# A change to a kernel

A Trainium2 kernel in raw Bass. Each change is traced through the code before it is run; then its result is given, and at the end why.

## The inputs

From the reference program:

~~~python
D_MODEL = 1024
BATCH = 1
SEQ = 1024
DEPTH = 1
DEC_BATCH = 1
DEC_SEQ = 32
PAST_LEN = 128
CHUNK = 64
D_POOL = 512
N_POOL_GROUPS = 4
POOL_GROUP = D_POOL // N_POOL_GROUPS
POOL_WINDOWS = (2, 4, 8, 16)
POOL_HIST = max(POOL_WINDOWS) - 1
D_CONV = 512
CONV_WIDTH = 31
CONV_HIST = CONV_WIDTH - 1
N_EXPERT_GROUPS = 4
EXPERTS_PER_GROUP = 8
TOP_K_INNER = 2
D_EXPERT = 256
IN_COLS = D_POOL + 2 * D_CONV + 2 * D_MODEL
RMS_EPS = 1e-6
LN_EPS = 1e-5
kernel_name = "gated_pool_conformer_hiermoe_stream"
_drawn_inputs = setup_inputs
def setup_inputs(seed: int = 0) -> dict:
    key = jax.random.key(seed)
    ks = jax.random.split(key, 24)
    n = lambda k, s, sc: jax.random.normal(k, s, jnp.float32) * sc
    G, E, F = N_EXPERT_GROUPS, EXPERTS_PER_GROUP, D_EXPERT
    return {
        'x_prompt': n(ks[0], (BATCH, SEQ, D_MODEL), 1.0),
        'x_sample': n(ks[1], (DEC_BATCH, DEC_SEQ, D_MODEL), 1.0),
        'state_pool': n(ks[2], (DEPTH, DEC_BATCH, POOL_HIST, D_POOL), 1.0),
        'state_conv': n(ks[3], (DEPTH, DEC_BATCH, CONV_HIST, D_CONV), 0.5),
        'g_mix': 1.0 + n(ks[4], (DEPTH, D_MODEL), 0.05),
        'w_in': n(ks[5], (DEPTH, D_MODEL, IN_COLS), D_MODEL ** -0.5),
        'w_pool_grp': n(ks[6], (DEPTH, N_POOL_GROUPS, POOL_GROUP, POOL_GROUP), POOL_GROUP ** -0.5),
        'pool_scale': 1.0 + n(ks[7], (DEPTH, D_POOL), 0.1),
        'w_pool_out': n(ks[8], (DEPTH, D_POOL, D_MODEL), D_POOL ** -0.5),
        'w_dw': n(ks[9], (DEPTH, CONV_WIDTH, D_CONV), CONV_WIDTH ** -0.5),
        'b_dw': n(ks[10], (DEPTH, D_CONV), 0.02),
        'ln_g': 1.0 + n(ks[11], (DEPTH, D_CONV), 0.05),
        'ln_b': n(ks[12], (DEPTH, D_CONV), 0.02),
        'w_conv_out': n(ks[13], (DEPTH, D_CONV, D_MODEL), D_CONV ** -0.5),
        'w_out': n(ks[14], (DEPTH, D_MODEL, D_MODEL), D_MODEL ** -0.5),
        'g_ffn': 1.0 + n(ks[15], (DEPTH, D_MODEL), 0.05),
        'w_rg': n(ks[16], (DEPTH, D_MODEL, G), D_MODEL ** -0.5),
        'b_rg': n(ks[17], (DEPTH, G), 0.01),
        'w_re': n(ks[18], (DEPTH, D_MODEL, G * E), D_MODEL ** -0.5),
        'b_re': n(ks[19], (DEPTH, G * E), 0.01),
        'w_gate': n(ks[20], (DEPTH, G, E, D_MODEL, F), D_MODEL ** -0.5),
        'w_up': n(ks[21], (DEPTH, G, E, D_MODEL, F), D_MODEL ** -0.5),
        'w_down': n(ks[22], (DEPTH, G, E, F, D_MODEL), F ** -0.5),
        'g_final': 1.0 + n(ks[23], (D_MODEL,), 0.05),
    }
def setup_inputs(seed=0):
    import zlib
    import numpy as np
    out = dict(_drawn_inputs(seed))
    spreads = {}
    factors = {'ln_b': 4.574, 'b_re': 3.455, 'b_rg': 5.94}
    for name, (base, spread) in spreads.items():
        noise = np.random.default_rng([zlib.crc32(name.encode()), seed]).standard_normal(out[name].shape)
        drawn = base * np.exp(spread * noise) if base else spread * noise
        out[name] = __import__('jax').numpy.asarray(drawn.astype(out[name].dtype))
    for name, factor in factors.items():
        out[name] = (out[name] * factor).astype(out[name].dtype)
    return out
~~~

## The kernel

This version passes the check below. Parts that the changes do not touch are left out, as marked.

~~~python
from contextlib import ExitStack
import concourse.bass as bass
from concourse import mybir
ACT = mybir.ActivationFunctionType
ALU = mybir.AluOpType
AX = mybir.AxisListType
F32 = mybir.dt.float32
F32R = mybir.dt.float32r
BF16 = mybir.dt.bfloat16
U32 = mybir.dt.uint32
I32 = mybir.dt.int32
P = 128
D = 1024
KD = D // P
# ... lines 15 to 17 left out
T = SEQ + DEC
# ... lines 19 to 21 left out
CH = T // 3
CHUNKS = 3
D_POOL = 512
D_CONV = 512
GR = D_POOL // P
PH = 15
CW = 31
HIST = CW - 1
UW = PH + SEQ + PH + DEC
VW = HIST + SEQ + HIST + DEC
CWID = SEQ + HIST + DEC
G = 4
E = 8
GE = G * E
F = 256
KF = F // P
NR = G + GE
CAP = 104
# ... lines 40 to 47 stand in the diff
EARLY = 6
BATCHES = ((0, EARLY), (EARLY, TILES))
WIDE = max(b - a for a, b in BATCHES)
RMS_EPS = 1e-6
LN_EPS = 1e-5
def build(nc, I, O):
    with ExitStack() as ctx:
        def sem(name):
            return ctx.enter_context(nc.semaphore(name))
        cursor = [16512]
        def region(nbytes):
            o = cursor[0]
            cursor[0] += (nbytes + 31) // 32 * 32
            assert cursor[0] <= 229344, cursor
            return o
        def at(name, shape, dt, offset):
            return nc.alloc_sbuf_tensor_at(name, shape, dt, offset=offset)
        def small(name, shape, dt=F32):
# ... lines 66 to 73 left out
        r_yp = region(2 * GR * T * 4)
        r_w = region(6 * KD * P * 4)
        r_s = region(2 * T * 4)
# ... lines 77 to 86 left out
        xs = at("xs", [P, XS, D], F32, r_yp)
        xn = at("xn", [P, XN, D], F32, r_yp + XS * D * 4)
        g_mix_b = at("g_mix_b", [P, D], F32, r_yp + (XS + XN) * D * 4)
        squares = at("squares", [P, D], F32, r_s)
        first_root = at("first_root", [P, 1], F32, r_s + 2 * D * 4)
        r_x = r_m + 30304
        W_AT = [(r_w + s * 4096, r_w + 12288 + s * 4096) for s in range(3)] + [(r_x, r_s + 4096)]
        w_raw = [at(f"w_raw{s}", [P, KD, P], F32, a) for s, (a, b) in enumerate(W_AT)]
        w_lo = [at(f"w_lo{s}", [P, KD, P], F32R, a) for s, (a, b) in enumerate(W_AT)]
        w_hi = [at(f"w_hi{s}", [P, KD, P], F32R, b) for s, (a, b) in enumerate(W_AT)]
# ... lines 97 to 103 left out
        assert 2 * UW * 4 <= 8704 and r_win + 8704 + T * 4 <= r_x
        d_hi = at("d_hi", [P, GR, T], F32R, r_yp)
        d_lo = at("d_lo", [P, GR, T], F32R, r_yp + GR * T * 4)
        y_hi = at("y_hi", [P, GR, T], F32R, r_yp)
        y_lo = at("y_lo", [P, GR, T], F32R, r_yp + GR * T * 4)
# ... lines 109 to 112 left out
        S = at("S", [P, 2, T], F32, r_s)
# ... lines 114 to 116 left out
        ln_pairs = at("ln_pairs", [P, 2, 2, LN_W], F32, r_s)
        ln_total = at("ln_total", [P, 2, LN_W], F32, r_s + 16 * LN_W)
        assert 24 * LN_W <= 2 * T * 4
        xr = at("xr", [P, 2, 512], F32, r_s)
        WO_AT = [[r_yp + q * 2 * T * 4 for q in range(4)], [r_uv + q * 8192 for q in range(4)]]
        wo_raw = [[at(f"wo_raw{h}{q}", [P, 2, 512], F32, o) for q, o in enumerate(WO_AT[h])] for h in range(2)]
        wo_lo = [[at(f"wo_lo{h}{q}", [P, 2, 512], F32R, o) for q, o in enumerate(WO_AT[h])] for h in range(2)]
        wo_hi = [[at(f"wo_hi{h}{q}", [P, 2, 512], F32R, o + 4096) for q, o in enumerate(WO_AT[h])] for h in range(2)]
        Gc = [at(f"Gc{j}", [P, T], F32, r_yp + (2 + j) * T * 4) for j in range(6)] + [S[:, 0, :], S[:, 1, :]]
# ... lines 126 to 136 left out
        h2 = at("h2", [P, 2, D], F32, r_w)
        h2T = at("h2T", [P, 2, KD, P], F32, r_w + 8192)
        g_ffn_b = at("g_ffn_b", [P, D], F32, r_w + 16384)
        w_r = at("w_r", [P, KD, NR], F32, r_w + 20480)
        b_r = at("b_r", [P, NR], F32, r_w + 21632)
        L = at("L", [P, TILES, NR], F32, r_w + 21792)
        squares2 = at("squares2", [P, D], F32, r_s + 4096)
# ... lines 144 to 168 left out
        assert cur[0] <= r_wo + 4096
        N9 = [P, TILES]
        nmax = const("nmax", [P, 1], start=r_s + 8192)
        np_f = const("np_f", [P, 1])
        swap = const("swap", N9)
        assert cur[0] <= r_s + 8448
        tg = const("tg", [P, WIDE, G], start=r_w + 23104)
        gm = const("gm", [P, WIDE])
        best = const("best", [P, TILES, E])
        at_best = const("at_best", [P, TILES, E], U32)
        pair = const("pair", [P, 2, WIDE])
        g_col = const("g_col", [P, KD])
        assert cur[0] <= r_w + 24576
        Ek = const("Ek", [P, 2, TILES, GE], start=r_yp + 28320)
        A = const("A", [P, TILES, GE], BF16)
        tmp = const("tmp", [P, 2, WIDE, GE])
        assert cur[0] <= r_yp + 32768
        slot_f = const("slot_f", [P, CAP], start=r_yp + 32768)
        rank = const("rank", [P, 2, TILES])
        gmax = const("gmax", N9)
        dg = const("dg", [P, TILES, G])
        zsum = const("zsum", N9)
        ex = const("ex", N9)
        den = const("den", N9)
        ge8 = const("ge8", [P, PASSES - 1])
        assert cur[0] <= r_yp + 33792
        slot_rows = const("slot_rows", [P, 2, TILES, 2, GE], BF16, start=r_uv + 32768)
        assert cur[0] <= r_yp
        w_off = [r_yp, r_h, r_h + 24576, r_uv]
        wgu = [at(f"wgu{u}", [P, 2, KD, F], F32, w_off[u]) for u in range(WB)]
# ... lines 199 to 210 stand in the diff
        act_out = at("act_out", [P, F], F32, r_w + 1024)
        AT_hi = at("AT_hi", [P, KF, P], F32R, r_w + 2048)
        AT_lo = at("AT_lo", [P, KF, P], F32R, r_w + 3072)
        end_AT = [at("end_AT_hi", [P, KF, P], F32R, r_h + 57344), at("end_AT_lo", [P, KF, P], F32R, r_h + 58368)]
        wdn_hi = [at("wdn_hi0", [P, D], F32R, r_w + 20480), at("wdn_hi1", [P, D], F32R, r_w + 12288)]
        end_hi = [at(f"end_hi{c}", [P, D], F32R, r_h + 49152 + c * 4096) for c in range(KF)]
        wdn_lo = [at(f"wdn_lo{u}", [P, KF, D], F32R, w_off[u] + 16384) for u in range(WB)]
        FIRST_AT = [r_yp + t * 4096 for t in range(4)] + [r_h + t * 4096 for t in range(4)] + [r_yp + 16384]
        SECOND_AT = [r_uv + t * 4096 for t in range(TILES - 1)] + [r_w + 4096]
        yy = [[at(f"yy{k}{t}", [P, D], F32, (FIRST_AT, SECOND_AT)[k][t]) for t in range(TILES)] for k in range(2)]
        wts = const("wts", [P, TILES, 2], start=r_h + 65536)
        g_idx = const("g_idx", [P, GE])
        wrap = const("wrap", [P, GE])
        found = const("found", [P, GE])
        s_idx = const("s_idx", [P, GE])
        g_now = const("g_now", [P, 4], U32)
        s_now = const("s_now", [P, WB], U32)
        np_i = const("np_i", [P, 2], I32)
        share = const("share", [P, TILES, 2])
        assert cur[0] <= r_m
        g_fin_b = at("g_fin_b", [P, D], F32, r_h + 61440)
        sq3 = at("sq3", [P, 2, D], F32, r_s)
        half_sums = at("half_sums", [P, 2], F32, r_s + 8192)
# ... lines 234 to 237 left out
        ps = ctx.enter_context(nc.psum_tensor("ps", [P, 8, 512], F32))
# ... lines 239 to 269 left out
        s_tail = sem("s_tail")
# ... lines 271 to 324 left out
        s_tx = sem("s_tx")
        s_xtA = sem("s_xtA")
        s_xtD = sem("s_xtD")
# ... lines 328 to 331 left out
        s_dnhi = sem("s_dnhi")
        s_dnlo = sem("s_dnlo")
        s_down = sem("s_down")
        s_yA = sem("s_yA")
        s_yD = sem("s_yD")
# ... lines 337 to 355 left out
        s_ys = [sem(f"s_ys{u}") for u in range(WB)]
# ... lines 357 to 363 left out
        def wait(eng, s, v):
            if not isinstance(v, int) or v > 0:
                eng.wait_ge(s, v)
# ... lines 367 to 388 left out
        def first(it):
            return isinstance(it, int) and it == 0
        def last(i, u):
            return isinstance(i, int) and i == GE // WB - 1 and u == WB - 1
        def ending(i, u):
            return isinstance(i, int) and i == GE // WB - 1 and u >= WB - 2
# ... lines 395 to 418 left out
        AT_PANEL = {p: m for m, p in enumerate(PANELS)}
# ... lines 420 to 428 left out
        EV_A = {p: i + 1 for i, p in enumerate(ev_A)}
        EV_D = {p: i + 1 for i, p in enumerate(ev_D)}
# ... lines 431 to 452 left out
        LAST_CO = NPAN - 1
        w_po_v = I["w_pool_out"][0].rearrange("(k p) m -> p k m", p=P)
        w_co_v = I["w_conv_out"][0].rearrange("(k p) m -> p k m", p=P)
        w_out_v = I["w_out"][0].rearrange("(k p) m -> p k m", p=P)
        M_TILES = [(0, 2), (2, 5), (5, TILES - 1)]
        def by_tile(j, a, b):
            return M[:, j, a * P:b * P].rearrange("p (t c) -> p t c", c=P)
        def m_ready(t):
            return KD - 1 + next(c + 1 for c in range(CHUNKS) if t < M_TILES[c][1] or c == CHUNKS - 1)
        TAIL = [8, 1, 3, 5, 0, 2, 4, 6, 7]
        SECOND_ORDER = [8, 1, 3, 0, 5, 2, 4, 6, 7]
        LN_PIECES = [(a, min(LN_W, CWID - a)) for a in range(0, CWID, LN_W)]
        END = TAIL[-1]
        ADDED = [t for t in TAIL[:-1] if t not in SUMMED]
        FIRST_ADDS = ADDED + [END]
        LEFT, RIGHT = slice(0, 512), slice(512, 1024)
        def total(t, n):
            return ps[:, t:t + 2, :].rearrange("p h d -> p (h d)") if t in SUMMED else x1[0:n, t, :]
# ... lines 471 to 477 stand in the diff
        RANK_BANK = (7, 3)
        FIND_BANK, FIND_AGAIN = 2, 4
        @block.sync
        def _(sp):
            def panel_load(m):
                s, K = slot_of(m), depth(m)
                if m > FIRST:
                    sp.wait_ge(s_mm, mm_count(slot_before(m), 2))
                sp.dma_start(w_raw[s][:, 0:K], panel_source(m)).then_inc(s_w[s], 16)
            def wo_load(h, q):
                sp.dma_start(wo_raw[h][q][:], w_out_v[:, 2 * q:2 * q + 2, h * 512:(h + 1) * 512]).then_inc(s_wo[h][q], 16)
            def residual_load(n):
                h, t = divmod(n, TILES)
                src, rows = x_rows(t)
                sp.dma_start(xr[0:rows, n % 2, :], src[:, h * 512:(h + 1) * 512]).then_inc(s_xr[n % 2], 16)
            for t in range(TILES):
                src, n = x_rows(t)
                if t >= XS:
# ... lines 496 to 501 left out
                if t == 5:
                    for q, v in enumerate(("b_dw", "ln_g", "ln_b", "pool_scale")):
# ... lines 504 to 548 left out
            def load(e, it, u, which, wait_used=True):
                parts = ((gate_v, wgu[u][:, 0], s_gp, PAIRS), (up_v, wgu[u][:, 1], s_gp, PAIRS), (down_v, wdn[u][:], s_down, 1))
                for n, (src, dst, s_used, each) in enumerate(parts):
                    if n not in which:
                        continue
                    if wait_used:
                        wait(sp, s_used, (it - WB + 1) * each)
                    s1 = src[e] if isinstance(e, int) else src[bass.ds(e, 1)].rearrange("a p k f -> (a p) k f")
# ... lines 557 to 559 left out
            for n in range(2 * TILES):
# ... lines 561 to 564 left out
                if h == 1 and t >= 2:
                    h2_store(t - 2)
                    for u, part in EARLY_LOADS[t]:
                        sp.wait_ge(s_o, TILES + 3 * u)
                        load(u * E, 0, u, (part,), False)
            h2_store(TILES - 2)
            load(2 * E, 0, 2, (2,), False)
            h2_store(TILES - 1)
            sp.wait_ge(s_o, 2 * TILES)
            load((WB - 1) * E, 0, WB - 1, (0, 1, 2), False)
            sp.wait_ge(s_sC, 2)
            for q, of in enumerate(("prompt", "sample")):
                sp.dma_start(O["new_conv_" + of][0, 0], ends_out[0:HIST, q, :]).then_inc(s_tail, 16)
                sp.dma_start(O["new_pool_" + of][0, 0], ends_out[HIST:HIST + PH, q, :]).then_inc(s_tail, 16)
            sp.wait_ge(s_xg[0], 16)
            for u in range(WB):
                load(u * E + 1, WB + u, u, (0, 1))
                if u > 0:
                    load((u - 1) * E + 1, WB + u - 1, u - 1, (2,))
            with sp.Fori(2, GE // WB) as i:
                for u in range(WB):
                    it = i * WB + u
                    load(u * E + i, it, u, (0, 1))
                    if u > 0:
                        load((u - 1) * E + i, it - 1, u - 1, (2,))
                    else:
                        load((WB - 1) * E + i - 1, it - 1, WB - 1, (2,))
# ... lines 592 to 595 left out
            with sp.If(n_pass > 1):
                with sp.Fori(1, n_pass) as p:
                    with sp.Fori(0, GE // WB) as i:
                        for u in range(WB):
                            load(u * E + i, p * GE + i * WB + u, u, (0, 1, 2))
# ... lines 601 to 603 left out
            for u in range(WB):
                sp.wait_ge(s_ys[u], more * (16 * (GE // WB)) + 16 * (GE // WB - 1))
            for t in range(4):
                rows_back(0, t, s_yf)
            sp.wait_ge(s_tx, n_pass * (2 * GE))
# ... lines 609 to 611 left out
            for u in range(WB):
                sp.wait_ge(s_ys[u], n_pass * (16 * (GE // WB)))
            for t in SECOND_ORDER:
                rows_back(1, t, s_yy[t])
            for i, t in enumerate(TAIL[:-1]):
                store(i, t)
            for h, cols in enumerate((LEFT, RIGHT)):
# ... lines 619 to 621 left out
            sp.wait_ge(s_tail, 64)
        @block.gpsimd
        def _(pool):
# ... lines 625 to 670 left out
            def x1_times_g(t, h):
                n = P if t < TILES - 1 else LAST
                pool.wait_ge(s_res, h * TILES + t + 1)
                cols = slice(h * 512, (h + 1) * 512)
# ... lines 675 to 706 left out
            def scatter(p, i, u):
                it = p * GE + i * WB + u
                pool.wait_ge(s_yA, it + 1)
                pool.wait_ge(s_yD, it + 1)
                pool.reg_add(s_bound, pool.zero_reg, 2 * T - 1)
                pool.indirect_dma_start(out=YK, out_offset=bass.IndirectOffsetOnAxis(ap=s_now[0:CAP, u:u + 1], axis=0),
                                        in_=Y[u][0:CAP, :], in_offset=None,
                                        bounds_check=s_bound, oob_is_err=False).then_inc(s_ys[u], 16)
# ... lines 715 to 733 left out
        def _(act):
            def h_hi_copy(t):
                n = P if t < TILES - 1 else LAST
                act.wait_ge(s_xT, t + 1)
                for q in range(2):
                    a = act.activation(h_hi[:, 4 * q:4 * q + 4, t * P:t * P + n], turned(t, q, n), ACT.Copy)
                a.then_inc(s_hhi, 1)
            def split_hi(m):
                s, K = slot_of(m), depth(m)
                act.wait_ge(s_w[s], 16 * load_count(m))
                act.activation(w_hi[s][:, 0:K], w_raw[s][:, 0:K], ACT.Copy).then_inc(s_whi, 1)
# ... lines 745 to 751 left out
            for t in range(TILES):
# ... lines 753 to 760 left out
                if t == 6:
                    act.wait_ge(s_ident, 2)
                    grow(V, 0, 0, 0, HIST, ACT.Copy)
                if t == 8:
                    grow(U, GR - 1, 2, 0, PH, ACT.Copy)
                    grow(V, 0, 0, 1, HIST, ACT.Copy)
# ... lines 767 to 777 left out
            act.activation(grp_hi[:], grp_raw[:], ACT.Copy).then_inc(s_grphi, 1)
            grow(U, GR - 1, 2, 1, PH, ACT.Copy)
            grow(V, 0, 0, 2, HIST, ACT.Sigmoid)
            grow(U, GR - 1, 2, 2, PH, ACT.Copy)
            def diff_hi(n):
                g = GR - 1 - n
                act.wait_ge(s_diff, n + 1)
                act.activation(d_hi[:, g, :], diff[:], ACT.Copy).then_inc(s_dhi, 1)
            def group_hi(i):
                g, c = GRP[i]
                act.wait_ge(s_grp, i + 1)
                act.activation(y_hi[:, g, c * CH:(c + 1) * CH], ps[:, 6 + i % 2, 0:CH], ACT.Copy,
# ... lines 790 to 793 left out
            def evict(m, c):
# ... lines 795 to 797 left out
                elif kind == "u":
                    grow(U, j, m, c, PH, ACT.Copy)
# ... lines 800 to 807 left out
            def ln_square(p):
                a, w = LN_PIECES[p]
                act.wait_ge(s_cen, p + 1)
                wait(act, s_qsum, p)
                act.activation(ln_sq[:, :, 0:w], C[:, :, a:a + w], ACT.Square).then_inc(s_csq, 1)
            def ln_root(p):
                w = LN_PIECES[p][1]
                act.wait_ge(s_var, p + 1)
                wait(act, s_norm, p)
# ... lines 817 to 826 left out
            def m_hi(j):
                act.wait_ge(s_madd, 3 * (j + 1))
                act.activation(m_parts[:, 0, j], by_tile(j, 0, TILES - 1), ACT.Copy)
                act.activation(m_parts_end[:, 0, j], M[:, j, FULL:T], ACT.Copy).then_inc(s_mhi, 1)
            def wo_split_hi(h, q):
                act.wait_ge(s_wo[h][q], 16)
                act.activation(wo_hi[h][q][:], wo_raw[h][q][:], ACT.Copy).then_inc(s_wohi, 1)
# ... lines 834 to 882 left out
            for c in range(CHUNKS):
                act.wait_ge(s_madd, 3 * (KD - 1) + c + 1)
                a, b = M_TILES[c]
                op = act.activation(m_parts[:, 0, KD - 1, a:b], by_tile(KD - 1, a, b), ACT.Copy)
                if c == CHUNKS - 1:
                    op = act.activation(m_parts_end[:, 0, KD - 1], M[:, KD - 1, FULL:T], ACT.Copy)
# ... lines 889 to 891 left out
            def h2_turned(t):
                n = P if t < TILES - 1 else LAST
                act.wait_ge(s_h2T, t + 1)
                wait(act, s_lg, t - 1)
                for q in range(2):
                    src = ps[:, 4 + q, :].rearrange("p (k t) -> p k t", k=4)[:, :, 0:n]
                    a = act.activation(h2T[:, t % 2, 4 * q:4 * q + 4, 0:n], src, ACT.Copy)
                a.then_inc(s_h2c, 1)
            def h2_scaled(t):
# ... lines 901 to 903 left out
                act.activation(h2[0:n, t % 2, :], h2[0:n, t % 2, :], ACT.Copy, scale=rstd[0:n, t:t + 1]).then_inc(s_h2e, 1)
            def rows_low(q):
                lo, hi = BATCHES[q]
                for k in range(2):
                    act.wait_ge(s_ek, 2 * q + k + 1)
                    act.activation(slot_rows[:, k, lo:hi, 1], Ek[:, k, lo:hi], ACT.Copy, scale=row_lo[:]).then_inc(s_lo, 1)
            for t in range(TILES):
# ... lines 911 to 914 left out
                wait(act, s_sq2, t)
# ... lines 916 to 924 left out
            def gate_hi(it, u, loads, j):
                act.wait_ge(s_wl[u], 32 * loads)
                wait(act, s_gp, (it - 1) * PAIRS + j + 1)
                act.activation(wgu_hi[j][:], wgu[u][:, :, PIECES[j], :], ACT.Copy).then_inc(s_gh, 1)
            act.wait_ge(s_h2st[1], 16 * (TILES // 2))
            act.wait_ge(s_lg, TILES)
            for j in range(PAIRS):
                act.wait_ge(s_wl[0], 32)
                act.activation(wgu_hi[j][:], wgu[0][:, :, PIECES[j], :], ACT.Copy).then_inc(s_gh, 1)
            rows_low(1)
            act.wait_ge(s_sT, 1)
            for q in range(2):
                op = act.activation(ends_out[:, q, :], ps[0:HIST + PH, 4 + 2 * q, :], ACT.Copy)
            op.then_inc(s_sC, 1)
            def exponentials():
                act.wait_ge(s_ra, 1)
                act.activation(dg[:], dg[:], ACT.Exp).then_inc(s_re, 1)
                act.wait_ge(s_ra, 2)
# ... lines 943 to 957 stand in the diff
                act.wait_ge(s_tact, it + 1)
                if out is AT_hi:
# ... lines 960 to 976 stand in the diff
                if last(i, u):
                    act.wait_ge(s_tx, 2 * it + 2)
                    down_hi(p, i, u, end_hi)
                act.wait_ge(s_gp, (it + 1) * PAIRS)
                wait(act, s_prod, it)
                act.activation(sg[0:CAP, :], ps[0:CAP, 2 + b, 0:F], ACT.Silu).then_inc(s_sg, 1)
                if not last(i, u):
                    x_turned(it + 1)
                    for j in range(AHEAD, PAIRS):
                        gate_hi(it + 1, (u + 1) % WB, p * (GE // WB) + i + (u + 1) // WB + 1, j)
                if last(i, u):
# ... lines 988 to 1000 stand in the diff
            def one(p):
                if not isinstance(p, int):
                    for j in range(PAIRS):
                        gate_hi(p * GE, 0, p * (GE // WB) + 1, j)
                x_turned(p * GE)
                if isinstance(p, int):
                    exponentials()
# ... lines 1008 to 1014 stand in the diff
                    for q, t in enumerate(SUMMED):
                        act.activation(w_diag[:, q, k, :], ident[:], ACT.Copy, scale=wts[:, t, k:k + 1]).then_inc(s_wd, 1)
                act.activation(end_diag[:], ident[:], ACT.Copy, scale=wts[:, END, 1:2]).then_inc(s_wd, 1)
                act.activation(sumsq[:, 0:1], eps_rms[:], ACT.Sqrt)
                for i, t in enumerate(TAIL[:-1]):
                    n = P if t < TILES - 1 else LAST
                    if t in SUMMED:
                        act.wait_ge(s_ps, SUMMED.index(t) + 1)
                    else:
                        act.wait_ge(s_fa, ADDED.index(t) + 1)
                    wait(act, s_fq, i - 1)
                    act.activation(sq3[0:n, i % 2, :], total(t, n), ACT.Square, accum_out=sumsq[0:n, t:t + 1]).then_inc(s_fq, 1)
                    act.wait_ge(s_fq, i + 1)
                    act.activation(rstd[0:n, t:t + 1], sumsq[0:n, t:t + 1], ACT.Sqrt, scale=1.0 / D,
                                   bias=eps_rms[0:n, :]).then_inc(s_fs, 1)
                act.wait_ge(s_fa, len(ADDED) + 1)
                act.activation(sq3[:, 0, LEFT], x1[:, END, LEFT], ACT.Square, accum_out=half_sums[:, 0:1]).then_inc(s_fq, 1)
                act.wait_ge(s_ps, len(SUMMED) + 1)
# ... lines 1033 to 1037 left out
        def _(dve):
# ... lines 1039 to 1178 left out
            halves = [0]
            def ln_add(src, q, w, s_done):
                dve.tensor_tensor(ln_pairs[:, q, :, 0:w], src[:, 0:2], src[:, 2:4], ALU.add).then_inc(s_half, 1)
                halves[0] += 1
                dve.wait_ge(s_half, halves[0])
                dve.tensor_tensor(ln_total[:, q, 0:w], ln_pairs[:, q, 0, 0:w], ln_pairs[:, q, 1, 0:w], ALU.add).then_inc(s_done, 1)
            def ln_mean_sum(p):
# ... lines 1186 to 1189 left out
                wait(dve, s_mean, p)
                ln_add(C[:, :, a:a + w], 0, w, s_csum)
            def ln_square_sum(p):
                w = LN_PIECES[p][1]
                dve.wait_ge(s_csq, p + 1)
                wait(dve, s_var, p)
# ... lines 1196 to 1311 left out
            def h2_tile(t):
                dve.wait_ge(s_rs2, t + 1)
                wait(dve, s_h2st[t % 2], 16 * (t // 2))
# ... lines 1315 to 1332 left out
            def choose(q):
# ... lines 1334 to 1346 left out
                chain(dve.scalar_tensor_tensor(out=only.rearrange("p t (g e) -> p t g e", g=G),
                                               in0=tgb.unsqueeze(3).to_broadcast((P, nb, G, E)), scalar=-1.0e30, in1=le,
# ... lines 1349 to 1422 left out
                dve.tensor_tensor(ex[:], best[:, :, 1], best[:, :, 0], ALU.subtract).then_inc(s_ra, 1)
                dve.wait_ge(s_cnt, 1)
                chain(dve.tensor_reduce(nmax[:], ps[:, 5, 0:GE], AX.X, ALU.max))
                chain(dve.tensor_tensor(ge8[:], nmax[:].to_broadcast((P, PASSES - 1)), thr[:], ALU.is_gt))
                chain(dve.tensor_reduce(np_f[:], ge8[:], AX.X, ALU.add))
                dve.tensor_scalar(np_i[:, 1:2], np_f[:], 0.0, None, ALU.add)
                dve.tensor_scalar(np_i[:, 0:1], np_f[:], 1.0, None, ALU.add).then_inc(s_np, 1)
                dve.wait_ge(s_re, 2)
                chain(dve.tensor_reduce(zsum[:], dg[:], AX.X, ALU.add))
                chain(dve.tensor_scalar(den[:], ex[:], 1.0, None, ALU.add))
                chain(dve.tensor_tensor(den[:], den[:], zsum[:], ALU.mult))
                dve.scalar_tensor_tensor(out=share[:, :, 0], in0=swap[:], scalar=0.5, in1=ex[:], op0=ALU.is_lt, op1=ALU.max)
                dve.tensor_tensor(share[:, :, 1], swap[:], ex[:], ALU.max)
                chain(dve.reciprocal(den[:], den[:]))
                chain(dve.tensor_tensor(wts[:], share[:], den[:].unsqueeze(2).to_broadcast((P, TILES, 2)), ALU.mult))
            def gate_lo(it, u, j):
                dve.wait_ge(s_gh, it * PAIRS + j + 1)
                dve.tensor_tensor(wgu_lo[u][:, :, PIECES[j], :], wgu[u][:, :, PIECES[j], :], wgu_hi[j][:].bitcast(F32),
# ... lines 1441 to 1452 stand in the diff
                return ap[0:rows, e:e + 1] if isinstance(e, int) else ap[0:rows, bass.ds(e, 1)]
# ... lines 1454 to 1473 stand in the diff
                it = p * GE + i * WB + u
                b = u % 2
                if not (isinstance(i, int) and i == GE // WB - 1):
                    g_column(u * E + i + 1, u)
                if last(i, u):
                    down_lo(it, u, end_hi)
                dve.wait_ge(s_sg, it + 1)
                wait(dve, s_tact, it)
                dve.tensor_tensor(act_out[0:CAP, :], sg[0:CAP, :], ps[0:CAP, 2 + b, F:2 * F], ALU.mult).then_inc(s_prod, 1)
                nu = (u + 1) % WB
                if not last(i, u):
                    x_turned(it + 1)
                    for j in range(AHEAD, PAIRS):
                        gate_lo(it + 1, nu, j)
                if last(i, u):
                    dve.wait_ge(s_tx, 2 * it)
# ... lines 1490 to 1499 stand in the diff
                    for j in range(AHEAD):
                        gate_lo(it + 2, (u + 2) % WB, j)
            def one(p):
                step_no = [0]
                def prep(op):
                    step_no[0] += 1
                    op.then_inc(s_prep, 1)
                    dve.wait_ge(s_prep, p * PREP + step_no[0])
                if not isinstance(p, int):
                    for k in range(2):
                        placed(k, 0, TILES).then_inc(s_where, 1)
                dve.wait_ge(s_rows, p + 1)
                if isinstance(p, int):
                    dve.wait_ge(s_ct, 2)
                slots = ps[0:CAP, FIND_BANK if isinstance(p, int) else FIND_AGAIN, 0:4 * GE]
                parts = slots.rearrange("p (h e) -> p e h", h=4)
                by_group = parts.rearrange("p (g e) h -> p g e h", g=G)
                offset = 0.0 if isinstance(p, int) else TOP
                if isinstance(p, int):
                    with nc.allow_low_precision(reason="row numbers are whole numbers below 4096"):
                        dve.tensor_reduce(g_now[0:CAP, 0:WB], by_group[:, :, 0, :], AX.X, ALU.add).then_inc(s_gc, WB)
                prep(dve.tensor_reduce(found[0:CAP], parts, AX.X, ALU.add))
                prep(dve.tensor_scalar(wrap[0:CAP], found[0:CAP], TOP - offset, pad_add[0:CAP, :], ALU.is_ge, ALU.mult))
                prep(dve.scalar_tensor_tensor(out=g_idx[0:CAP], in0=found[0:CAP], scalar=offset, in1=wrap[0:CAP],
                                              op0=ALU.add, op1=ALU.add))
                if not isinstance(p, int):
                    dve.tensor_copy(g_now[0:CAP, 0:WB], g_idx[0:CAP].rearrange("p (g e) -> p g e", g=G)[:, :, 0]).then_inc(s_gc, WB)
                prep(dve.tensor_scalar(s_idx[0:CAP], found[0:CAP], 2.0, 2.0 * offset, ALU.mult, ALU.add))
                prep(dve.tensor_reduce(wrap[0:CAP], slots[:, 2 * GE:4 * GE].rearrange("p (h e) -> p e h", h=2), AX.X, ALU.add))
                prep(dve.scalar_tensor_tensor(out=s_idx[0:CAP], in0=wrap[0:CAP], scalar=0.0, in1=s_idx[0:CAP],
                                              op0=ALU.is_lt, op1=ALU.add))
                prep(dve.tensor_scalar(rank[:], rank[:], -float(CAP), None, ALU.add))
                if isinstance(p, int):
                    dve.wait_ge(s_cnt, 1)
                for j in range(PAIRS):
                    gate_lo(p * GE, 0, j)
                x_turned(p * GE)
                if isinstance(p, int):
                    passes_and_weights()
# ... lines 1539 to 1545 stand in the diff
            def add_expert(t, k, cols, s_done):
                n = rows_of(t)
                dve.scalar_tensor_tensor(out=x1[0:n, t, cols], in0=yy[k][t][0:n, cols], scalar=wts[0:n, t, k:k + 1],
                                         in1=x1[0:n, t, cols], op0=ALU.mult, op1=ALU.add).then_inc(s_done, 1)
            def add_first(t):
                dve.wait_ge(s_yf, 16 * TILES)
                add_expert(t, 0, slice(0, D), s_f1)
            def add_second(t):
                dve.wait_ge(s_yy[t], 16)
                dve.wait_ge(s_f1, FIRST_ADDS.index(t) + 1)
                add_expert(t, 1, LEFT if t == END else slice(0, D), s_fa)
            def finish(t):
                i, n = TAIL.index(t), rows_of(t)
                dve.wait_ge(s_fs, i + 1)
                dve.reciprocal(rstd[0:n, t:t + 1], rstd[0:n, t:t + 1]).then_inc(s_fr, 1)
                dve.wait_ge(s_fr, i + 1)
                dve.scalar_tensor_tensor(out=x1[0:n, t, :], in0=total(t, n), scalar=rstd[0:n, t:t + 1],
                                         in1=g_fin_b[0:n, :], op0=ALU.mult, op1=ALU.mult).then_inc(s_fo, 1)
# ... lines 1564 to 1590 left out
        def _(pe):
            def product(m, c, hi, lo):
                s, K = slot_of(m), depth(m)
                for k in range(K):
                    for q, (a, r) in enumerate(((w_hi, hi), (w_hi, lo), (w_lo, hi))):
# ... lines 1596 to 1644 left out
            def grouped(i):
# ... lines 1646 to 1653 left out
                for q, (a, r) in enumerate(((grp_hi, d_hi), (grp_hi, d_lo), (grp_lo, d_hi))):
                    op = pe.matmul(ps[:, 6 + i % 2, 0:CH], a[:, g, :], r[:, g, c * CH:(c + 1) * CH], start=(q == 0), stop=(q == 2))
                op.then_inc(s_grp, 1)
            def mean(p):
                w = LN_PIECES[p][1]
                pe.wait_ge(s_csum, p + 1)
                wait(pe, s_cen, p)
                pe.matmul(ps[:, 6, 0:w], ln_mean[:], ln_total[:, 0, 0:w], start=True, stop=True).then_inc(s_mean, 1)
            def variance(p):
                w = LN_PIECES[p][1]
                pe.wait_ge(s_qsum, p + 1)
                wait(pe, s_lstd, p)
# ... lines 1666 to 1689 left out
            def h2_turn(t):
                n = P if t < TILES - 1 else LAST
                pe.wait_ge(s_res, TILES + t + 1)
                wait(pe, s_h2c, t)
# ... lines 1694 to 1697 left out
            def logits(t):
# ... lines 1699 to 1702 left out
                wait(pe, s_lrow, t)
# ... lines 1704 to 1735 left out
            def out_part(n, ks):
                h, t = divmod(n, TILES)
                for k in ks:
# ... lines 1739 to 1746 left out
                    else:
                        o = 2 * KD * FULL + k * 2 * LAST
                        both = hT[:, o:o + P]
                        terms = ((both, wo_hi), (both, wo_lo))
                    for q, (a, w) in enumerate(terms):
# ... lines 1752 to 1778 left out
            logits(TILES - 2)
            h2_turn(TILES - 1)
            ranks_before()
            logits(TILES - 1)
            find(0)
            pe.wait_ge(s_lrow, TILES)
            pe.wait_ge(s_sC, 1)
            for q in range(2):
                for g in range(GR):
                    m = pe.transpose(ps[0:HIST + PH, 4 + 2 * q, g * P:(g + 1) * P], ends[:, q, g, :], ident[:])
            m.then_inc(s_sT, 1)
            keep_running(0, 1)
            ranks(1)
            keep_running(0, 3)
            find(1).then_inc(s_rows, 1)
            for t in range(TILES):
                m = pe.matmul(ps[:, 5, 0:GE], one_b[:], A[:, t, :], start=(t == 0), stop=(t == TILES - 1))
            m.then_inc(s_cnt, 1)
# ... lines 1797 to 1804 stand in the diff
                    if c % 4 == 3:
                        m.then_inc(s_tx, 1)
            def act_turn(it, u):
                pe.wait_ge(s_prod, it + 1)
                turned_in = act_out[0:CAP, :].rearrange("r (p c) -> r c p", c=KF)
                for c in range(KF):
                    m = pe.transpose(ps[:, 2 + u % 2, c * P:c * P + CAP], turned_in[:, c, :], ident[0:CAP, 0:CAP])
                m.then_inc(s_tact, 1)
            def down(it, u, halves, turned, columns=(0, 1)):
                A_hi, A_lo = turned
                b = u % 2
                pe.wait_ge(s_act, it + 1)
                wait(pe, s_yA, it - 1)
                wait(pe, s_yD, it - 1)
                pe.wait_ge(s_dnlo, it + 1)
                for h in columns:
                    cols = slice(h * 512, (h + 1) * 512)
                    for c in range(KF):
                        for q, (a, w) in enumerate(((A_hi, halves[c][:, cols]), (A_lo, halves[c][:, cols]),
                                                    (A_hi, wdn_lo[u][:, c, cols]))):
                            m = pe.matmul(ps[0:CAP, 4 + 2 * b + h, :], a[:, c, 0:CAP], w, start=(c + q == 0),
                                          stop=(c == KF - 1 and q == 2))
                if columns[-1] == 1:
                    m.then_inc(s_down, 1)
            def step(p, i, u):
                it = p * GE + i * WB + u
                b = u % 2
# ... lines 1832 to 1851 stand in the diff
                if last(i, u):
                    down(it - 1, u - 1, wdn_hi, (AT_hi, AT_lo), (0,))
                    act_turn(it, u)
                    down(it - 1, u - 1, wdn_hi, (AT_hi, AT_lo), (1,))
                else:
                    if not (isinstance(i, int) and i == 0 and u == 0):
                        down(it - 1, (u - 1) % WB, wdn_hi, (AT_hi, AT_lo))
                    act_turn(it, u)
            def one(p):
                if isinstance(p, int):
                    keep_running(0, 14)
                else:
                    wait(pe, s_yA, p * GE)
                    for k in range(2):
                        pe.wait_ge(s_where, 2 * p + 2 + k + 1)
                        for t in range(TILES):
                            m = pe.matmul(ps[0:CAP, FIND_AGAIN, 2 * k * GE:2 * (k + 1) * GE], where[:, k, t, :],
                                          slot_rows[:, k, t].rearrange("p h e -> p (h e)"),
# ... lines 1870 to 1873 left out
                n = pass_count(pe) if isinstance(p, int) else None
# ... lines 1875 to 1890 left out
            def tail(passes):
                residual(0)
                residual(2)
                pe.wait_ge(s_yA, passes * GE)
                pe.wait_ge(s_yD, passes * GE)
# ... lines 1896 to 1929 left out
~~~

## The check

Each version is built for the chip and then run in the instruction-level simulator with its race detector on. The run must end, and the outputs must be finite and agree with the reference within bounds. A version can fail by a data race, a semaphore race, a deadlock, NaN or inf, wrong values, a read of memory that it has not written, or a refusal by the build. The simulator fills memory that was never written with NaN and refuses most reads of bytes that still belong to an earlier tile.

## Change 1, to the kernel above

~~~diff
--- before.py
+++ after.py
@@ -40,8 +40,7 @@
 PASSES = (T + CAP - 1) // CAP
 TOP = 2048.0
 WB = 4
-WHOLE = 1
-PIECES = [slice(c, min(c + 2, KD)) for c in range(WHOLE, KD, 2)]
+PIECES = [slice(c, c + 2) for c in range(0, KD, 2)]
 PAIRS = len(PIECES)
 AHEAD = 2
 SUMMED = (0, 2, 4, 6)
@@ -199,12 +198,10 @@
         wdn = [at(f"wdn{u}", [P, KF, D], F32, w_off[u] + 16384) for u in range(WB)]
         X = at("X", [P, 4, D], F32, r_h + 49152)
         Y = [at(f"Y{u}", [P, D], F32, o) for u, o in enumerate((r_uv + 24576, r_uv + 28672, r_s + 4352, r_wo))]
-        XT = at("XT", [P, WHOLE, P], F32, r_yp + 24576)
-        XT_hi = at("XT_hi", [P, KD - WHOLE, P], F32R, r_yp + 24576 + WHOLE * P * 4)
-        XT_lo = at("XT_lo", [P, KD - WHOLE, P], F32R, r_yp + 24576 + KD * P * 4)
-        assert 24576 + (2 * KD - WHOLE) * P * 4 <= 32768
+        XT_hi = at("XT_hi", [P, KD, P], F32R, r_yp + 24576)
+        XT_lo = at("XT_lo", [P, KD, P], F32R, r_yp + 28672)
         wgu_lo = [at(f"wgu_lo{u}", [P, 2, KD, F], F32R, w_off[u]) for u in range(WB)]
-        wgu_hi = [at(f"wgu_hi{j}", [P, 2, 2, F], F32R, (r_w + 4096, r_w + 8192, r_s, r_w + 16384)[j])[:, :, 0:PIECES[j].stop - PIECES[j].start]
+        wgu_hi = [at(f"wgu_hi{j}", [P, 2, 2, F], F32R, (r_w + 4096, r_w + 8192, r_s, r_w + 16384)[j])
                   for j in range(PAIRS)]
         where = at("where", [P, 2, TILES, CAP], BF16, r_yp + 24576)
         sg = at("sg", [P, F], F32, r_w)
@@ -471,7 +468,7 @@
         def act_turned(u):
             return ps[:, 2 + u % 2, 0:KF * P].rearrange("p (c t) -> p c t", c=KF)[:, :, 0:CAP]
         def split_chunks(rows=P):
-            return ps[:, 0:2, :].rearrange("p b (c t) -> p (b c) t", c=4)[:, WHOLE:KD, 0:CAP]
+            return ps[:, 0:2, :].rearrange("p b (c t) -> p (b c) t", c=4)[:, :, 0:CAP]
         BIAS, LN_G, LN_B, SCALE = 0, GR, 2 * GR, 3 * GR
         AT_TAPS, AT_CONV, AT_VECS = PH, PH + CW, PH + CW + HIST
         PREP = 7
@@ -943,15 +940,12 @@
                 act.activation(ex[:], ex[:], ACT.Exp).then_inc(s_re, 1)
                 act.activation(sumsq[:, 0:1], eps_rms[:], ACT.Silu)
             def x_turned(it):
-                act.wait_ge(s_tx, 2 * it + 1)
+                if first(it):
+                    for n, part in enumerate(PIECES):
+                        act.wait_ge(s_tx, n // 2 + 1)
+                        act.activation(XT_hi[:, part, 0:CAP], split_chunks()[:, part], ACT.Copy).then_inc(s_xtA, 1)
+                    return
                 wait(act, s_gp, it * PAIRS)
-                act.activation(XT[:, :, 0:CAP], ps[:, 0, :].rearrange("p (c t) -> p c t", c=4)[:, 0:WHOLE, 0:CAP],
-                               ACT.Copy).then_inc(s_xtA, 1)
-                if first(it):
-                    act.activation(XT_hi[:, 0:4 - WHOLE, 0:CAP], split_chunks()[:, 0:4 - WHOLE], ACT.Copy).then_inc(s_xtA, 1)
-                    act.wait_ge(s_tx, 2 * it + 2)
-                    act.activation(XT_hi[:, 4 - WHOLE:, 0:CAP], split_chunks()[:, 4 - WHOLE:], ACT.Copy).then_inc(s_xtA, 1)
-                    return
                 act.wait_ge(s_tx, 2 * it + 2)
                 act.activation(XT_hi[:, :, 0:CAP], split_chunks(), ACT.Copy).then_inc(s_xtA, 1)
             def at_hi(u, it, out):
@@ -960,17 +954,20 @@
                     wait(act, s_down, it)
                 act.activation(out[:, :, 0:CAP], act_turned(u), ACT.Copy).then_inc(s_athi, 1)
             n_pass = []
-            def y_out(it, u, uses):
+            def y_out(it, u, uses, shared):
                 act.wait_ge(s_down, it + 1)
                 wait(act, s_ys[u], 16 * uses)
                 if isinstance(it, int) and it == 0:
                     act.wait_ge(s_tail, 64)
-                act.activation(Y[u][0:CAP, 0:512], ps[0:CAP, 4 + 2 * (u % 2), :], ACT.Copy).then_inc(s_yA, 1)
+                b = 4 + 2 * (u % 2)
+                if shared:
+                    act.activation(Y[u][0:CAP, 0:512], ps[0:CAP, b, :], ACT.Copy).then_inc(s_yA, 1)
+                else:
+                    act.activation(Y[u][0:CAP, :].rearrange("p (h d) -> p h d", h=2), ps[0:CAP, b:b + 2, :], ACT.Copy).then_inc(s_yA, 1)
             def down_hi(p, i, u, halves):
                 act.wait_ge(s_wn[u], 16 * (p * (GE // WB) + i + 1))
                 for c in range(KF):
-                    op = act.activation(halves[c][:], wdn[u][:, c, :], ACT.Copy)
-                op.then_inc(s_dnhi, 1)
+                    act.activation(halves[c][:], wdn[u][:, c, :], ACT.Copy).then_inc(s_dnhi, 1)
             def step(p, i, u):
                 it = p * GE + i * WB + u
                 b = u % 2
@@ -988,13 +985,14 @@
                     at_hi(u, it, end_AT[0])
                 if last(i, u) and isinstance(p, int):
                     n_pass.append(pass_count(act))
-                if not (isinstance(i, int) and i == 0 and u == 0):
-                    y_out(it - 1, (u - 1) % WB, p * (GE // WB) + i + (u - 1) // WB)
-                if not last(i, u):
+                if last(i, u):
+                    y_out(it - 1, (u - 1) % WB, p * (GE // WB) + i + (u - 1) // WB, True)
+                else:
                     at_hi(u, it, AT_hi)
-                if not last(i, u):
                     wait(act, s_down, it)
                     down_hi(p, i, u, wdn_hi)
+                    if not (isinstance(i, int) and i == 0 and u == 0):
+                        y_out(it - 1, (u - 1) % WB, p * (GE // WB) + i + (u - 1) // WB, False)
                 if not ending(i, u):
                     for j in range(AHEAD):
                         gate_hi(it + 2, (u + 2) % WB, p * (GE // WB) + i + (u + 2) // WB + 1, j)
@@ -1008,7 +1006,7 @@
                 for j in range(AHEAD):
                     gate_hi(p * GE + 1, 1, p * (GE // WB) + 1, j)
                 groups(act, step, p)
-                y_out(p * GE + GE - 1, WB - 1, (p + 1) * (GE // WB) - 1)
+                y_out(p * GE + GE - 1, WB - 1, (p + 1) * (GE // WB) - 1, True)
                 return n_pass[0]
             def tail(passes):
                 for k in range(2):
@@ -1441,12 +1439,12 @@
                                   ALU.subtract).then_inc(s_gl, 1)
             def x_turned(it):
                 if first(it):
-                    for n, part in enumerate((slice(0, 4 - WHOLE), slice(4 - WHOLE, KD - WHOLE))):
-                        dve.wait_ge(s_xtA, n + 2)
+                    for n, part in enumerate(PIECES):
+                        dve.wait_ge(s_xtA, n + 1)
                         dve.tensor_tensor(XT_lo[:, part, 0:CAP], split_chunks()[:, part], XT_hi[:, part, 0:CAP].bitcast(F32),
                                           ALU.subtract).then_inc(s_xtD, 1)
                     return
-                dve.wait_ge(s_xtA, 2 * it + 3)
+                dve.wait_ge(s_xtA, PAIRS + it)
                 wait(dve, s_gp, it * PAIRS)
                 dve.tensor_tensor(XT_lo[:, :, 0:CAP], split_chunks(), XT_hi[:, :, 0:CAP].bitcast(F32), ALU.subtract).then_inc(s_xtD, 1)
             def column(ap, e, rows=CAP):
@@ -1454,20 +1452,21 @@
             def g_column(e, u):
                 dve.tensor_copy(g_now[:, u:u + 1], column(g_idx, e, P)).then_inc(s_gc, 1)
             n_pass = []
-            def y_out(it, u, uses, e):
+            def y_out(it, u, uses, e, shared):
+                wait(dve, s_ys[u], 16 * uses)
+                if not shared:
+                    dve.tensor_copy(s_now[0:CAP, u:u + 1], column(s_idx, e)).then_inc(s_yD, 1)
+                    return
+                dve.tensor_copy(s_now[0:CAP, u:u + 1], column(s_idx, e))
                 dve.wait_ge(s_down, it + 1)
-                wait(dve, s_ys[u], 16 * uses)
-                if isinstance(it, int) and it == 0:
-                    dve.wait_ge(s_tail, 64)
-                dve.tensor_copy(s_now[0:CAP, u:u + 1], column(s_idx, e))
                 dve.tensor_copy(Y[u][0:CAP, 512:1024], ps[0:CAP, 5 + 2 * (u % 2), :]).then_inc(s_yD, 1)
             def at_lo(u, it, parts):
                 dve.wait_ge(s_athi, it + 1)
                 dve.tensor_tensor(parts[1][:, :, 0:CAP], act_turned(u), parts[0][:, :, 0:CAP].bitcast(F32),
                                   ALU.subtract).then_inc(s_act, 1)
             def down_lo(it, u, halves):
-                dve.wait_ge(s_dnhi, it + 1)
                 for c in range(KF):
+                    dve.wait_ge(s_dnhi, it * KF + c + 1)
                     op = dve.tensor_tensor(wdn_lo[u][:, c, :], wdn[u][:, c, :], halves[c][:].bitcast(F32), ALU.subtract)
                 op.then_inc(s_dnlo, 1)
             def step(p, i, u):
@@ -1490,10 +1489,11 @@
                     at_lo(u, it, end_AT)
                 if last(i, u) and isinstance(p, int):
                     n_pass.append(pass_count(dve))
-                if not (isinstance(i, int) and i == 0 and u == 0):
-                    y_out(it - 1, (u - 1) % WB, p * (GE // WB) + i + (u - 1) // WB, (u - 1) * E + i if u > 0 else (WB - 1) * E + i - 1)
                 if not last(i, u):
                     at_lo(u, it, (AT_hi, AT_lo))
+                if not (isinstance(i, int) and i == 0 and u == 0):
+                    y_out(it - 1, (u - 1) % WB, p * (GE // WB) + i + (u - 1) // WB, (u - 1) * E + i if u > 0 else (WB - 1) * E + i - 1,
+                          last(i, u))
                 if not last(i, u):
                     down_lo(it, u, wdn_hi)
                 if not ending(i, u):
@@ -1539,7 +1539,7 @@
                 for j in range(AHEAD):
                     gate_lo(p * GE + 1, 1, j)
                 groups(dve, step, p)
-                y_out(p * GE + GE - 1, WB - 1, (p + 1) * (GE // WB) - 1, GE - 1)
+                y_out(p * GE + GE - 1, WB - 1, (p + 1) * (GE // WB) - 1, GE - 1, True)
                 return n_pass[0]
             def rows_of(t):
                 return P if t < TILES - 1 else LAST
@@ -1797,8 +1797,8 @@
             def x_turn(it, u, quarter):
                 pe.wait_ge(s_xg[u], 16 * (quarter + 1))
                 if not first(it):
-                    pe.wait_ge(s_xtA, 2 * it + 1)
-                    pe.wait_ge(s_xtD, it + 1)
+                    pe.wait_ge(s_xtA, PAIRS + it - 1)
+                    pe.wait_ge(s_xtD, PAIRS + it - 1)
                 for c in range(KD):
                     r = P if c == 0 else CAP
                     m = pe.transpose(ps[:, c // 4, (c % 4) * P:(c % 4) * P + r], X[0:r, u, c * P:(c + 1) * P], ident[0:r, 0:r])
@@ -1832,20 +1832,18 @@
                 both = ps[0:CAP, 2 + b, :].rearrange("p (h f) -> p h f", h=2)
                 if isinstance(i, int) and i == 0 and u == 0:
                     pe.wait_ge(s_prep, (p + 1) * PREP)
-                pe.wait_ge(s_xtA, 1 if first(it) else 2 * it + 2)
+                pe.wait_ge(s_xtA, 1 if first(it) else PAIRS + it)
                 wait(pe, s_act, it - 1)
                 pe.wait_ge(s_wl[u], 32 * (p * (GE // WB) + i + 1))
-                for c in range(WHOLE):
-                    pe.matmul(both, XT[:, c, 0:CAP], wgu[u][:, :, c, :], start=(c == 0), stop=False)
-                pe.wait_ge(s_xtD, 1 if first(it) else it + 2)
+                pe.wait_ge(s_xtD, 1 if first(it) else PAIRS + it)
                 for j in range(PAIRS):
-                    if first(it) and j == 1:
-                        pe.wait_ge(s_xtD, 2)
+                    if first(it) and j > 0:
+                        pe.wait_ge(s_xtD, j + 1)
                     pe.wait_ge(s_gl, it * PAIRS + j + 1)
                     for k, c in enumerate(range(PIECES[j].start, PIECES[j].stop)):
                         for q, (a, w) in enumerate(((XT_hi, wgu_hi[j][:, :, k, :]), (XT_lo, wgu_hi[j][:, :, k, :]),
                                                     (XT_hi, wgu_lo[u][:, :, c, :]))):
-                            m = pe.matmul(both, a[:, c - WHOLE, 0:CAP], w, start=(c + q == 0), stop=(c == KD - 1 and q == 2))
+                            m = pe.matmul(both, a[:, c, 0:CAP], w, start=(c + q == 0), stop=(c == KD - 1 and q == 2))
                     m.then_inc(s_gp, 1)
                 if not last(i, u):
                     x_turn(it + 1, (u + 1) % WB, p * (GE // WB) + i + (u + 1) // WB)
~~~

### Trace

1. The diff, in order.
- `WHOLE` goes. `PIECES` becomes (0,2),(2,4),(4,6),(6,8), and `PAIRS` stays 4.
- `XT` goes. `XT_hi` and `XT_lo` become [P,8,128] at r_yp+24576 and r_yp+28672. `wgu_hi[3]` is used whole.
- `split_chunks` covers chunks 0–7 of banks 0 and 1.
- ScalarE `x_turned`: four `s_xtA` increments for tile 0, one per later tile. The VectorE and TensorE counts follow.
- ScalarE `y_out` copies both halves unless `shared`, and moves after `at_hi` and `down_hi`. VectorE `y_out` then writes only `s_now`.
- `s_dnhi` counts per c.
- The TensorE step drops the fp32 chunk-0 matmul.

2. Space. `XT_hi` is 8·128·4 = 4096 bytes, ending at r_yp+28672. `XT_lo` ends at r_yp+32768, where `slot_f` begins, so they touch without overlap. `XT_lo` started at 28672 before and now reaches 512 bytes further. `tmp` starts at 28320+2304+576 = 31200 and ends at 32736, so the new bytes are the end of `tmp`, already overlapped from 31200. `tmp`'s uses are left out; `XT_lo` is written by VectorE after `dve.wait_ge(s_rows, p + 1)` and `dve.wait_ge(s_cnt, 1)`. The latter closes the TensorE reads of `A`.

3. `wgu_hi[3]`: r_w+16384 to 20480, between `wdn_hi1` (ending at 16384) and `wdn_hi0` (starting at 20480). The old `g_ffn_b` there is finished, because ScalarE waits `s_lg` for TILES, which covers VectorE's reads, and `s_xg8` for GpSimd's. Closed.

4. Counts of `s_xtA`. Tile 0 gives 4, so tile n ends at 4+n. VectorE waits `PAIRS + it`: 5 for tile 1, 35 for tile 31. TensorE `x_turn(1)` waits 4 on both semaphores, and `x_turn(32)`, in a second pass, waits 35, which is the total after tile 31. The matmuls of tile n wait 4+n. For tile 0 they wait `s_xtD` 1, then j+1 for j=1..3, and VectorE raises it only after the matching `s_xtA`. No cycle or shortfall. Users in left-out lines cannot be checked.

5. WAR on `XT_hi`: for tile n>0 ScalarE waits `s_gp` 4n, so the matmuls of tile n-1 have finished. VectorE has the same wait. Tile 0 waits `s_tx` 1 for pieces 0 and 1, and 2 for pieces 2 and 3. `n // 2 + 1` matches bank 0 holding chunks 0–3 and bank 1 holding 4–7.

6. Can ScalarE and VectorE be in one bank together at tile 0? ScalarE copies piece 0 of bank 0, raises `s_xtA` to 1, and goes on to piece 1, also bank 0. VectorE waits `n + 1` = 1 and reads piece 0 of bank 0. Nothing orders those two reads; the same holds for pieces 2 and 3 in bank 1. The old split was one part per bank, so ScalarE had left a bank before VectorE entered it. The Trainium skill's PSUM page says two such reads in one bank and quadrant collide on hardware, even at disjoint columns. They modify no PSUM byte, though, and write different SBUF tensors. Whether the simulator's detector rejects a pair of reads is not settled by the printed lines. This remains open as a risk.

7. Matmul flags: `start=(c + q == 0)` is true only at j=0, c=0, q=0, and `stop` at c=7, q=2. `a[:, c, 0:CAP]` is in range. `gate_lo` now splits chunk 0 too, in place, after `s_gh`; the raw chunk has no TensorE reader left. Columns CAP to 127 of `XT_hi` are unwritten and unread. Three hi/lo products per chunk give the precision the other chunks already had.

8. `down_hi`: two increments per tile. VectorE waits `it * KF + c + 1`: 1, 2 for tile 0; 63, 64 for tile 31. While ScalarE reads `wdn[u][:, 1]`, VectorE overwrites `wdn[u][:, 0]`: disjoint bytes. `s_dnlo` comes after both, so TensorE sees both `halves`.

9. `y_out` without the VectorE copy: VectorE no longer waits `s_down` in it before it raises `s_yD` for tile n. Does a reader rely on it? `scatter` waits both `s_yA` and `s_yD`, and TensorE `down` waits both. `s_yA` now follows the ScalarE read of both banks and the whole write of `Y[u]`; `s_yD` follows `s_now`. Reuse is covered by `s_ys[u]` on both engines: the first `uses` of each u is 0, and tile 4 waits 16. Tile 0's `s_tail` 64 remains on ScalarE, the only writer of `Y[0]` then.

10. Does ScalarE now overwrite something VectorE still needs? The right half of `Y[2]` is r_s+6400 to 8448, over `nmax` and `swap`. ScalarE reaches it after `s_down` 3; `down(2)` needs `s_act` 3, raised by VectorE after `passes_and_weights`. Ordered.

11. The new order for deadlock. In a middle step, tile 10, TensorE runs `down(9)` then `act_turn(10)`. `down(9)` waits `s_yA` and `s_yD` 8, given by `y_out(7)` in step 8. ScalarE runs `at_hi(10)` on `s_tact` 11, `down_hi(10)` on `s_down` 10, then `y_out(9)` on `s_down` 10. None of those needs `y_out(9)`.

12. The last trip: `down(30)` waits 29, from `y_out(28)` in step 29. `y_out(30)` and `y_out(31)` are shared: ScalarE bank 4 or 6, VectorE bank 5 or 7. `down(31)` waits 30, from step 30. The totals reach 32 for both semaphores, as `tail` needs.

13. Operand legality: `ps[0:CAP, b:b+2, :]` is a ScalarE read of two banks into SBUF. The skill's advanced details allow one instruction to read multiple PSUM banks. Banks 4–5 and 6–7 alternate with TensorE's output, and `down(n)`, which writes the pair that `y_out(n-2)` read, waits `s_yA` n-1, given by that `y_out`, so no write meets that read.

14. Weighing. Counts, storage and the reordered handshakes close. The riskiest new access is tile 0's VectorE read of piece 0 beside ScalarE's read of piece 1 in bank 0. Data order there is closed by `dve.wait_ge(s_xtA, n + 1)`, but bank sharing is not. With no byte changed by either read, a pass is forecast, with a bank conflict as the main alternative.

Verdict before the run: it passes the check (chance of passing: 62 in 100).

### Result

The version failed with a data race.

~~~text
PsumBankConflict: PSUM bank conflict (core 0): DVE READ(ps) and the earlier Activation READ(ps) both use PSUM bank 0, partitions 0-31, and nothing orders them: the earlier instruction is Activation instruction #281 and engine DVE is only synchronized with Activation instructions through #280.
Prior Instruction I-1626 : ACT Activation wait:S[s_tx]>=1 out=[dt.float32r@XT_hi_186_set+256:[[1024, 128], [128, 2], [1, 104]]] in=[dt.float32@ps_set+256:[[4096, 128], [128, 2], [1, 104]], 0, 1, 0] func=ActivationFunctionType.Copy  update:S[s_xtA]++1
Current Instruction I-4166 : DVE TensorTensor wait:S[s_xtA]>=1 out=[dt.float32r@XT_lo_187_set:[[1024, 128], [128, 2], [1, 104]]] in=[dt.float32@ps_set:[[4096, 128], [128, 2], [1, 104]], dt.float32@XT_hi_186_set:[[1024, 128], [128, 2], [1, 104]]] op=AluOpType.subtract  update:S[s_xtD]++1
~~~

## Trying a fix

Step 6 found this fault. I-4166 is its VectorE read of piece 0 after `s_xtA` 1; I-1626, Activation #281, is its ScalarE read of piece 1 in bank 0. VectorE must wait for the bank's second copy: count 2 for bank 0, count 4 for bank 1.

~~~diff
--- before.py
+++ after.py
@@ -1441,5 +1441,5 @@
                 if first(it):
                     for n, part in enumerate(PIECES):
-                        dve.wait_ge(s_xtA, n + 1)
+                        dve.wait_ge(s_xtA, 2 * (n // 2 + 1))
                         dve.tensor_tensor(XT_lo[:, part, 0:CAP], split_chunks()[:, part], XT_hi[:, part, 0:CAP].bitcast(F32),
                                           ALU.subtract).then_inc(s_xtD, 1)
~~~

VectorE waits 2, 2, 4, 4, so ScalarE has finished both reads of a bank before VectorE enters it, in bank 1 as well. ScalarE gives those counts after `s_tx` alone, so no cycle arises, and the later totals stay 4 + n. Left-out users of the counts, and a second fault behind the first in the moved `y_out`, remain possible; the printed orders there appear closed. Chance of passing: 85 in 100.

The patched version passed the check.

The run confirms that waits of 2, 2, 4 and 4 order both banks of tile 0, and it reported no second fault; the patched version was not run on a chip. This is a cure: each new wait ends at the last ScalarE copy from that bank. It gives up the overlap of VectorE's first subtraction in a bank with ScalarE's second copy from it. The rest of the change stays. Bank 1 raised no message of its own.

## Why change 1 failed

The rule comes from the Trainium skill's PSUM page: two engines may not be in one bank and quadrant together, reads against reads included, whatever the columns. Before the change, tile 0's split had one part per bank and VectorE waited `n + 2`, so ScalarE's copies from a bank were over before VectorE entered it.

A chip would be harmed if the reads overlap in time: that page measured a ScalarE read against a VectorE read raising `PSUM_COLLISION`, with colliding readers mostly getting wrong data. The failing version was not run on a chip.

The trace in hindsight. Step 6 found the exact pair, and even that the old split kept one part per bank. It noted that the reads "modify no PSUM byte" and left the pair open as a risk, and step 14 forecast a pass on that ground. That weighing in step 14 was the false step: the page cited in step 6 counts reads against reads as a collision, so an unordered pair in one bank is a fault by the rule even when neither read changes a byte.

In bank 1, where step 6 says "the same holds", VectorE's piece 2 waits for 3, while ScalarE's piece 3 follows that increment. The patched version raises that wait to 4.

In step 2, `XT_lo` reaches 512 bytes further, 32256 to 32768, and `tmp` ends at 32736, so the new bytes cover only its last 480. The closing there leans on `s_cnt` for `A`, not on the readers of `tmp`.

To carry over. When a copy out of PSUM is cut into smaller pieces with a semaphore after each, check that the engine released by one piece does not enter the bank and quadrant from which the first engine still takes the next; reads on both sides conflict too.
